# A change to a kernel

A Trainium2 kernel in raw Bass. Each change is traced through the code before it is run; then its result is given, and at the end why.

## The inputs

From the reference program:

~~~python
D_MODEL = 1024
BATCH = 1
SEQ = 256
DEPTH = 1
DEC_BATCH = 8
DEC_SEQ = 1
PAST_LEN = 2048
PAGE_SIZE = 128
MLA_HEADS = 8
Q_LORA = 256
KV_LORA = 128
QK_NOPE = 128
QK_ROPE = 64
V_HEAD = 128
ROPE_THETA = 10000.0
ATTN_SCALE = (QK_NOPE + QK_ROPE) ** -0.5
Q_BLOCK = 128
GLA_HEADS = 4
GLA_DK = 128
GLA_DV = 256
GLA_RANK = 16
GLA_TAU = 16.0
GLA_CHUNK = 64
N_MEM = 256
MEM_HEADS = 4
MEM_HEAD_DIM = 128
N_EXPERTS = 32
TOP_K = 4
D_FF = 1024
SWIGLU_LIMIT = 7.0
SWIGLU_ALPHA = 1.702
EPS = 1e-6
MLA_V_WIDTH = MLA_HEADS * V_HEAD
GLA_K_WIDTH = GLA_HEADS * GLA_DK
GLA_V_WIDTH = GLA_HEADS * GLA_DV
MEM_WIDTH = MEM_HEADS * MEM_HEAD_DIM
IN_SPLITS = (Q_LORA, KV_LORA, QK_ROPE, GLA_K_WIDTH, GLA_K_WIDTH, GLA_V_WIDTH, GLA_V_WIDTH, GLA_RANK, D_MODEL, D_MODEL)
D_IN = Q_LORA + KV_LORA + QK_ROPE + 2 * GLA_K_WIDTH + 2 * GLA_V_WIDTH + GLA_RANK + 2 * D_MODEL
kernel_name = "hybrid_mla_gla_moe_decode_step"
~~~

The reference program's inputs, by name, type and shape:

~~~text
x_prompt: float32 [1, 256, 1024]
x_sample: float32 [8, 1, 1024]
cache_kv_latent: float32 [1, 160, 128, 128]
cache_k_rope: float32 [1, 160, 128, 64]
state_gla: float32 [1, 8, 4, 128, 256]
cache_mem_k: float32 [1, 8, 256, 4, 128]
cache_mem_v: float32 [1, 8, 256, 4, 128]
page_table: int32 [8, 16]
mem_prompt: float32 [1, 256, 1024]
g_attn: float32 [1, 1024]
w_in: float32 [1, 1024, 5584]
g_q: float32 [1, 256]
g_kv: float32 [1, 128]
w_uq: float32 [1, 256, 1536]
w_uk: float32 [1, 128, 8, 128]
w_uv: float32 [1, 128, 8, 128]
w_a2: float32 [1, 16, 512]
b_a: float32 [1, 512]
g_gla: float32 [1, 256]
w_o_mla: float32 [1, 1024, 1024]
w_o_gla: float32 [1, 1024, 1024]
w_out: float32 [1, 1024, 1024]
g_mem: float32 [1, 1024]
w_mk: float32 [1, 1024, 512]
w_mv: float32 [1, 1024, 512]
g_cross: float32 [1, 1024]
w_mq: float32 [1, 1024, 512]
w_mo: float32 [1, 512, 1024]
g_ffn: float32 [1, 1024]
w_router: float32 [1, 1024, 32]
b_router: float32 [1, 32]
w_gate_up: float32 [1, 32, 1024, 2048]
b_gate_up: float32 [1, 32, 2048]
w_down: float32 [1, 32, 1024, 1024]
b_down: float32 [1, 32, 1024]
g_final: float32 [1024]
~~~

## The kernel

This version passes the check below. Parts that the changes do not touch are left out, as marked.

~~~python
from contextlib import ExitStack
import numpy as np
import concourse.bass as bass
from concourse import mybir
ALU = mybir.AluOpType
ACT = mybir.ActivationFunctionType
F32 = mybir.dt.float32
I32 = mybir.dt.int32
U32 = mybir.dt.uint32
AX = mybir.AxisListType.X
P = 128
D = 1024
KC = D // P
PROMPT, SAMPLE = 256, 8
T = PROMPT + SAMPLE
TILES = [(0, 128), (128, 128), (256, 8)]
H_MLA, NOPE, ROPE, LORA = 8, 128, 64, 128
H_GLA, DK, DV, CH = 4, 128, 256, 64
# ... lines 19 to 26 left out
ATTN_SCALE = float((NOPE + ROPE) ** -0.5)
# ... lines 28 to 34 left out
GAINS = {"g_attn": 0, "g_mem": 8, "g_cross": 16, "g_ffn": 24, "g_final": 32, "g_q": 40, "g_kv": 42, "g_gla": 43, "b_a": 45}
# ... lines 36 to 41 left out
N_CONST = sum(n for _, n in CONSTS.values())
KEPT = CONSTS["before"][0] + CONSTS["before"][1]
A_NORMED, A_TABLE = 19840, 19840 + KC * T
A_SMALL = A_TABLE + N_CONST - KEPT
MOE_END = 13352
ARENA = MOE_END + 3 * SLOT
assert A_SMALL + 896 + 1024 <= ARENA
def constants():
# ... lines 50 to 78 left out
    pick = np.zeros((8, 8, 32), f)
    for b in range(8):
        pick[b, b] = 1
# ... lines 82 to 92 stand in the diff
       + ["gg4", "gg5"] + [f"go{n}" for n in range(4)] + ["gg6", "gg7"]
       + [f"zm{c}" for c in range(8)] + [f"zg{c}" for c in range(5)] + ["spick"] + [f"zg{c}" for c in range(5, 8)]
# ... lines 95 to 97 left out
LI = {n: i for i, n in enumerate(LIN)}
# ... lines 99 to 105 stand in the diff
        + ["cwt"])
TI = {n: i for i, n in enumerate(TURN)}
RING = [("in_a", "kr"), ("uq", "qr3"), ("mk", "mk3"), ("mv", "mv1"), ("gv0", "gv3"), ("gq", "gq3"), ("gk", "gk3"), ("gv1", "gv7"),
# ... lines 109 to 112 left out
RING_SLOT = [0, 3, 1, 2, 0, 1, 2, 0, 1, 2, 0, 1, 2, 0, 1, 3, 1, 2, 0, 3, 1, 2, 0]
# ... lines 114 to 120 left out
def build(nc, ins, outs, consts, gains):
# ... lines 122 to 126 left out
    with ctx:
        sems = {}
        def S(name):
            if name not in sems:
                sems[name] = ctx.enter_context(nc.semaphore("s_" + name))
            return sems[name]
        def sb(name, n, dt=F32, p=P):
            return ctx.enter_context(nc.sbuf_tensor(name, [p, n], dt))
        B = [ctx.enter_context(nc.psum_tensor(f"bank{i}", [P, 512], F32)) for i in range(8)]
        TURN_BANKS, SCORE_BANK = [B[5], B[6]], B[7]
# ... lines 137 to 142 left out
        A = sb("arena", ARENA)
# ... lines 144 to 146 left out
        def con(name, p=P):
            o, n = CONSTS[name]
            return C[0:p, o:o + n] if o < KEPT else table[0:p, o - KEPT:o - KEPT + n]
        ident, ones = con("ident"), con("ones")
        def slot(n):
            if n < RING_SLOTS:
                return ring[:, n * SLOT:(n + 1) * SLOT]
            o = {6: MOE_END, 7: 0, 8: MOE_END + SLOT, 9: MOE_END + 2 * SLOT}[n]
            return A[:, o:o + SLOT]
        def view(o, n, b=None):
            v = A[:, o:o + n]
            return v if b is None else v.rearrange("p (a b) -> p a b", b=b)
        X = ring[:, 4 * SLOT:6 * SLOT]
# ... lines 160 to 172 left out
        def small(n, b=None):
            v = view(o[0], n, b)
            o[0] += n
# ... lines 176 to 183 stand in the diff
        KEYS_LATENT = [15408, 2048, 3072, 7328, 16432, 4160, 5184, A_SMALL + 896]
        KEYS_ROPE = [17456, 10496, 11008, 12608, 17968, 11552, 12064, 14816]
        KTl, KTr = [view(a, 1024) for a in KEYS_LATENT], [view(a, 512) for a in KEYS_ROPE]
        def both_halves(keys, at, j, rows, c, block):
            v = keys[j][rows, 32 * c:32 * c + 32]
            return bass.AP(v.tensor, v.offset, [list(v.ap[0]), [at[j + 4] - at[j], 2], [block, 8], [1, 32]])
        ukT = view(7328, 1024)
# ... lines 191 to 203 stand in the diff
        b_r = sb("b_router_sb", NE)
        def lin_bank(name):
            return B[LI[name] % 4]
        def turn_bank(name):
            return B[7] if name == "cwt" else TURN_BANKS[TI[name] % 2]
        def turn_sem(name):
# ... lines 210 to 215 stand in the diff
            eng.wait_ge(S("product_full"), LI[name] + 1)
# ... lines 217 to 221 left out
        def w_ready(eng, name):
            n = RI[name]
            eng.wait_ge(S(f"slot{RING_SLOT[n]}_loaded"), 16 * (len(before_in_slot(n)) + 1))
# ... lines 225 to 232 left out
        lat = [xview(1024 * i, 1024, 128) for i in range(4)]
        rop = [xview(4096 + 512 * i, 512) for i in range(4)]
        pv = xview(5408, 512, 128)
        o_past = xview(5920, 256, 128)
# ... lines 237 to 256 left out
        vs_tok = view(A_SMALL + 256, 256)
# ... lines 258 to 266 stand in the diff
                return [(v_tok[:, c, 512 * g:512 * g + 512], P, (0, 512))]
# ... lines 268 to 331 left out
        def hn_part(i):
            tt, g = ROWS[i]
            n = TILES[tt][1]
            src = row_bank(i)[0:n, :].rearrange("t (p k) -> t k p", k=KC)
# ... lines 336 to 339 left out
        def _(sp):
# ... lines 341 to 456 left out
            sp.wait_ge(S(f"slot{DOWN_SLOT[0]}_used"), npass * N_DOWN)
            r = GAINS["g_final"]
            sp.dma_start(g_rows, gains[r:r + KC, :].rearrange("(o c) p -> o (c p)", o=1).to_broadcast([P, D])).then_inc(S("g_rows"), 16)
            for tt, (t0, n) in enumerate(TILES):
                dst = y_prompt[0, t0:t0 + n, :] if tt < 2 else y_sample[:, 0, :]
# ... lines 462 to 464 left out
                sp.dma_start(dst, y_tok[0:n, tt, :]).then_inc(S("y_stored"), 16)
# ... lines 466 to 473 stand in the diff
            for g in range(4):
# ... lines 475 to 479 left out
            def store_state(b):
                pool.wait_ge(S("state_half"), 2 * b + 2)
# ... lines 482 to 488 stand in the diff
            pool.wait_ge(S("idx"), 2)
            pool.wait_ge(S("turn_full"), TI["m7"] + 1)
            for n in range(16):
# ... lines 492 to 494 left out
                if n == 7:
                    turned(pool, "ckvt")
                    turned(pool, "krt")
                    for tt, (t0, m) in enumerate(TILES):
                        dl = o_lat_p[0, 0, t0:t0 + m, :] if tt < 2 else o_lat_s[0, :, 0, :]
                        dr = o_rope_p[0, 0, t0:t0 + m, :] if tt < 2 else o_rope_s[0, :, 0, :]
                        pool.dma_start(dl, ckv_tok[0:m, tt, :]).then_inc(S("stored"), 16)
                        pool.dma_start(dr, kr_tok[0:m, tt, :]).then_inc(S("stored"), 16)
            for n in range(16):
# ... lines 504 to 508 left out
                if n == 7:
                    pool.wait_ge(S("mem_k_turned"), 1)
                    for a in range(4):
                        rows = slice(32 * a, 32 * a + 32)
                        pool.dma_start(o_memk_p[0, 0].rearrange("(x i) h d -> i h x d", i=32)[:, :, :, rows],
                                       mk_blocks[rows, :].rearrange("p (h x j) -> p h x j", h=H_MEM, x=8)).then_inc(S("mem_k_stored"), 16)
# ... lines 515 to 581 left out
        def _(pe):
            order = [0, 0]
            def open_bank(name):
                assert LIN[order[0]] == name, name
                order[0] += 1
                if LI[name] >= 4:
                    pe.wait_ge(S("product_out"), LI[name] - 3)
            def lin(name, parts, width, m=P):
                open_bank(name)
                for j, (l, r) in enumerate(parts):
                    mm = nc.tensor.matmul(lin_bank(name)[0:m, 0:width], l, r, start=(j == 0), stop=(j == len(parts) - 1))
                mm.then_inc(S("product_full"), 1)
            def turn(name, parts):
                assert TURN[order[1]] == name, name
                order[1] += 1
                i = TI[name]
                if i >= 2:
                    pe.wait_ge(turn_sem(name), i // 2)
                for at, src in parts:
                    k, m = src.shape[0], src.shape[-1]
                    r = src.base_partition()
                    mm = nc.tensor.transpose(turn_bank(name)[0:m, at:at + k], src, ident[r:r + k, r:r + k])
                mm.then_inc(S("turn_full"), 1)
# ... lines 605 to 652 left out
            def input_half(name, a, m, half):
# ... lines 654 to 662 left out
                if half == 1:
                    mm.then_inc(S("product_full"), 1)
# ... lines 665 to 680 left out
            for g in range(2):
# ... lines 682 to 688 stand in the diff
                turn(f"m{c}", [(128 * t, m_tok[:, t, c * P:(c + 1) * P]) for t in range(2)])
            lin_done(pe, "kr")
            lin("rotk", [(con("rot"), krT)], T)
# ... lines 692 to 700 left out
            for j in range(4):
# ... lines 702 to 707 left out
                mm.then_inc(S("product_full"), 1)
# ... lines 709 to 723 left out
            pe.wait_ge(S("q_copies"), 1)
            open_bank("qb")
            for c in range(4):
                nc.tensor.matmul(lin_bank("qb")[:, 64 * c:64 * c + 64], copies[:, P * c:P * c + P], big4[:, :, PROMPT:T], start=True, stop=True)
                mm = nc.tensor.matmul(lin_bank("qb")[:, 256 + 32 * c:288 + 32 * c], copies[:, P * c:P * c + P], q_pairs[:, :, PROMPT:T],
                                      start=True, stop=True)
# ... lines 730 to 762 stand in the diff
            past_scores(0)
            w_ready(pe, "mv")
            lin("mv0", [(memT[:, k, 0:P], w("mv", 8, 512)[:, k, :]) for k in range(KC)], 512)
# ... lines 766 to 768 left out
            open_bank("ga")
            for k in range(KC):
                rows = slice(32 * (k % 4), 32 * (k % 4) + 32)
# ... lines 772 to 791 stand in the diff
                        turn_last_rows(f"v{4 + g}", [gvT[:, 4 * g + j, T - 32:T] for j in range(4)])
                    for tt in range(2):
                        for g in range(2):
                            turn(f"v{2 * tt + g}", [(128 * j, gvT[:, 4 * g + j, P * tt:P * tt + P]) for j in range(4)])
            def values_up(h):
                w_ready(pe, "uv")
# ... lines 798 to 804 stand in the diff
                    for qb, cols in QUERY_BLOCKS:
                        nc.tensor.matmul(SCORE_BANKS[h % 2][:, cols], big4[:, h, qb * P:qb * P + P], ckvT[:, 0:(qb + 1) * P],
# ... lines 807 to 817 left out
            def unit_values(h):
# ... lines 819 to 821 left out
                nc.tensor.matmul(out[:, 0:P], ckv_tok[:, 0, :], t[:, 0, :], start=True, stop=True)
                nc.tensor.matmul(out[:, P:2 * P], ckv_tok[:, 0, :], t[:, 1, :], start=True, stop=False)
# ... lines 824 to 842 stand in the diff
                unit_turn(u)
# ... lines 844 to 848 left out
                turn_at_unit(u)
# ... lines 850 to 855 stand in the diff
                        lin_done(pe, "ol1")
# ... lines 857 to 868 left out
            def chunk_scores(tt):
# ... lines 870 to 876 left out
                mm.then_inc(S("product_full"), 1)
# ... lines 878 to 883 left out
            def chunk_products(h):
                for odd in range(2):
                    open_bank(f"kv{2 * h + odd}")
                for tt in range(2):
                    for odd in range(2):
                        rows = slice(CH * odd, CH * odd + CH)
# ... lines 890 to 913 left out
            for n in range(4):
                tt, pair = n // 2, n % 2
                open_bank(f"go{n}")
                for h in (2 * pair, 2 * pair + 1):
                    at = DV * (h % 2)
                    for odd in range(2):
                        rows = slice(CH * odd, CH * odd + CH)
# ... lines 921 to 1091 left out
            nc.tensor.matmul(ranks[:, 0:2 * NE], con("before"), take_wide[:, NE:3 * NE], start=False, stop=False)
            nc.tensor.matmul(ranks[:, 2 * NE:3 * NE], ones, take[:, 0, :], start=False, stop=True).then_inc(S("product_full"), 1)
# ... lines 1094 to 1288 left out
        def _(act):
            order = [0]
            steps = [0]
            def link(ins):
                steps[0] += 1
                ins.then_inc(S("act_step"), 1)
                act.wait_ge(S("act_step"), steps[0])
            def out(name, dst, func=ACT.Copy, m=P, width=T, src=None, **kw):
                assert LIN[order[0]] == name, name
                order[0] += 1
                lin_full(act, name)
                nc.scalar.activation(dst, lin_bank(name)[0:m, 0:width] if src is None else src, func, **kw).then_inc(S("product_out"), 1)
# ... lines 1301 to 1303 left out
            def turn_out(name, parts):
                assert TI[name] % 2 == 1, name
                act.wait_ge(S("turn_full"), TI[name] + 1)
                for dst, m, (a, b) in parts:
                    ins = nc.scalar.copy(dst, turn_bank(name)[0:m, a:b])
                ins.then_inc(S("turned_by_act"), 1)
# ... lines 1310 to 1338 left out
            for c in range(1, KC, 2):
                act.wait_ge(S("turn_full"), TI[f"m{c}"] + 1)
# ... lines 1341 to 1354 left out
                out(f"rot{j}", q_turned[:, j, :])
# ... lines 1356 to 1384 stand in the diff
            def early(*numbers):
                for n in numbers:
                    if n < len(EARLY):
                        group, c = EARLY[n][:2], int(EARLY[n][2])
# ... lines 1389 to 1402 stand in the diff
                if u == 1:
                    link(nc.scalar.activation(gb, gb, ACT.Exp, scale=-1.0))
                if u == 2:
                    nc.scalar.activation(gb, gb, ACT.Ln, bias=1.0).then_inc(S("softplus"), 1)
# ... lines 1407 to 1409 left out
                if u == 7:
                    nc.scalar.activation(ge[:, :, PROMPT:T], gla[:, :, PROMPT:T], ACT.Exp, scale=1.0 / 16).then_inc(S("decays"), 1)
# ... lines 1412 to 1414 left out
                if u == 9:
                    nc.scalar.activation(gb[:, :, 0:PROMPT], gb[:, :, 0:PROMPT], ACT.Exp, scale=-1.0 / 16).then_inc(S("k_factors"), 1)
# ... lines 1417 to 1420 left out
            def unit_exp(h):
                act.wait_ge(S("shifted"), h + 1)
                for qb, cols in QUERY_BLOCKS:
                    u = 2 * h + qb
                    ins = nc.scalar.activation(att[h % 2][:, cols], att[h % 2][:, cols], ACT.Exp, bias=nmx[:, u:u + 1],
                                               accum_out=nmx[:, 16 + u:17 + u])
# ... lines 1427 to 1429 left out
            for h in range(8):
# ... lines 1431 to 1444 left out
                for name in AT_UNIT.get(h, []):
                    i = int(name[2])
                    if name[:2] == "uv":
                        if i == 0:
                            act.wait_ge(S("mem_k_stored"), 64)
# ... lines 1450 to 1455 stand in the diff
            out("uv7", big3[:, 7, :])
            def outer_products(b):
                act.wait_ge(S(f"lat{b % 4}"), 16 * (8 + b // 4 + 1))
# ... lines 1459 to 1461 left out
                for half in range(2):
                    if b:
                        act.wait_ge(S("state_half"), 2 * b - 1 + half)
                    for h in (2 * half, 2 * half + 1):
                        ins = nc.scalar.activation(outer[half][:, DV * (h % 2):DV * (h % 2) + DV], v_wide[b % 4][:, DV * h:DV * h + DV], ACT.Copy,
                                                   scale=gkT[:, h, PROMPT + b:PROMPT + b + 1])
# ... lines 1468 to 1470 left out
            def chunk_product(n):
                h, odd = n // 2, n % 2
# ... lines 1473 to 1492 left out
            for n in range(4):
                tt, pair = n // 2, n % 2
                lin_full(act, f"go{n}")
                for j in range(2):
                    i = 2 * n + j
                    nc.scalar.activation(gla_out[:, i, 0:PROMPT], lin_bank(f"go{n}")[:, DV * j:DV * j + DV], ACT.Square,
                                         accum_out=gla_sum[:, i:i + 1]).then_inc(S("gla_squared"), 1)
# ... lines 1500 to 1505 left out
            for c in range(KC):
# ... lines 1507 to 1509 left out
                if c == 3:
                    for h in range(H_GLA):
                        if TI[f"gt{h}"] % 2:
                            act.wait_ge(S("turn_full"), TI[f"gt{h}"] + 1)
                            for j in range(2):
                                ins = nc.scalar.activation(gla_out[:, 2 * h + j, 0:PROMPT], turn_bank(f"gt{h}")[:, DV * j:DV * j + DV], ACT.Copy,
                                                           scale=gT[:, GAINS["g_gla"] + j:GAINS["g_gla"] + j + 1])
# ... lines 1517 to 1560 left out
            def probs_out(h):
                if TI[f"xp{h}"] % 2:
                    turn_out(f"xp{h}", [(xattT[h % 2].rearrange("p a b -> p (a b)"), P, (0, 512))])
# ... lines 1564 to 1677 left out
            def squares_of_rows(tt, g):
                i, n = 2 * tt + g, TILES[tt][1]
                act.wait_ge(S("sum_rows"), i + 1)
                nc.scalar.activation(y_junk[0:n, i, :], Y_BANK[tt][g][0:n, :], ACT.Square, scale=float(D ** -0.5),
                                     accum_out=y_mean[0:n, i:i + 1]).then_inc(S("sum_squared"), 1)
# ... lines 1683 to 1699 left out
        def _(dve):
            V = nc.vector
            steps = [0]
            def link(ins):
                steps[0] += 1
                ins.then_inc(S("dve_step"), 1)
                dve.wait_ge(S("dve_step"), steps[0])
            def turn_out(name, parts):
                assert TI[name] % 2 == 0, name
                dve.wait_ge(S("turn_full"), TI[name] + 1)
                for dst, m, (a, b) in parts:
                    ins = V.tensor_copy(dst, turn_bank(name)[0:m, a:b])
                ins.then_inc(S("turned_by_dve"), 1)
# ... lines 1713 to 1716 left out
            def scale_by_rms(k, src, dst, gain, nchunk, width, dim, rs, groups=1):
# ... lines 1718 to 1721 left out
                V.reciprocal(rs[:, :, 0:width], rs[:, :, 0:width]).then_inc(S("inverse"), 1)
# ... lines 1723 to 1727 left out
            def inverse_of_mean(heads):
                link(V.tensor_scalar(gla_scale[:, heads], gla_sum[:, heads], 1.0 / DV, EPS, ALU.mult, ALU.add))
                V.reciprocal(gla_scale[:, heads], gla_scale[:, heads]).then_inc(S("gla_inverse"), 1)
            def inverse_of_squares(k, dim, rs):
                dve.wait_ge(S("square_sums"), k - 1)
                link(V.tensor_scalar(rs, B[4][:, 0:T], 1.0 / dim, EPS, ALU.mult, ALU.add))
                V.reciprocal(rs, rs).then_inc(S("inverse"), 1)
# ... lines 1735 to 1737 left out
            def bc(v, shape):
                return v.to_broadcast(shape)
# ... lines 1740 to 1742 left out
            V.memset(w_a2_sb, 0.0).then_inc(S("cleared"), 1)
# ... lines 1744 to 1751 stand in the diff
                V.tensor_copy(h_T[:, c, :], X_BANK[c][:, 0:T]).then_inc(S("x_copied"), 1)
# ... lines 1753 to 1760 left out
            def input_out(name, dst):
                lin_full(dve, name)
                V.tensor_tensor(dst, lin_bank(name)[:, 0:T], rstd2[:, 0, :], ALU.mult).then_inc(S("product_out"), 1)
# ... lines 1764 to 1776 left out
            input_out("kr", krT)
# ... lines 1778 to 1784 stand in the diff
                    .then_inc(S("turned_by_dve"), 1)
# ... lines 1786 to 1790 left out
            V.tensor_tensor(krT, krT, rotk, ALU.add).then_inc(S("roped"), 1)
            scale_by_rms(4, ckvT[:, None, :], ckvT[:, None, :], "g_kv", 1, T, LORA, rstd)
            def turn_keys(n):
                j = n % 4
                if n >= 8:
                    dve.wait_ge(S("past_scores"), 1)
                dve.wait_ge(S(f"lat{j}"), 16 * (n // 4 + 1))
                V.transpose(KTl[n % 8], flat(lat[j]))
                dve.wait_ge(S(f"rope{j}"), 16 * (n // 4 + 1))
                V.transpose(KTr[n % 8], rop[j]).then_inc(S("keys_turned"), 1)
            turn_keys(0)
# ... lines 1802 to 1808 stand in the diff
            link(V.tensor_tensor(q_turned, q_turned, bc(con("sin")[:, None, :], [P, 4, T]), ALU.mult))
            V.tensor_tensor(q_pairs, q_pairs, q_turned, ALU.add).then_inc(S("roped"), 1)
# ... lines 1811 to 1813 left out
            V.tensor_tensor(own_lat[:, :, 0:8], big4[:, :, PROMPT:T].rearrange("p h b -> p b h"), bc(ckvT[:, PROMPT:T, None], [P, 8, 8]), ALU.mult)\
                .then_inc(S("q_sample"), 1)
            for odd in range(2):
                half = slice(64 * odd, 64 * odd + 64)
                V.tensor_tensor(own_rope[half, :, odd:8:2], q_pairs[half, :, PROMPT:T].rearrange("p j b -> p b j"),
# ... lines 1819 to 1865 stand in the diff
                    dve.wait_ge(S("turn_full"), TI[f"pt{h - 2}"] + 1)
# ... lines 1867 to 1885 left out
            def recurrence_step(u):
# ... lines 1887 to 1892 left out
                if u in (6, 7):
                    dve.wait_ge(S("cumulated"), 4)
                    for h in (2 * u - 12, 2 * u - 11):
                        bh = gb[:, h, 0:PROMPT].rearrange("p (c t) -> p c t", c=NCH)
                        V.tensor_tensor(gtmp[:, h, 0:PROMPT].rearrange("p (c t) -> p c t", c=NCH), bc(bh[:, :, CH - 1:CH], [P, NCH, CH]), bh,
                                        ALU.subtract).then_inc(S("to_chunk_end"), 1)
# ... lines 1899 to 1916 left out
            unit_scores(1)
# ... lines 1918 to 1928 stand in the diff
                    lin_done(dve, "mk3")
                    V.transpose(mk_blocks, flat(memk)).then_inc(S("mem_k_turned"), 1)
                if h % 2 and h < 7:
                    unit_scores(h + 1)
                    unit_scores(h + 2)
                    unit_probs(h + 1)
# ... lines 1935 to 1940 stand in the diff
                t = PROMPT + b
# ... lines 1942 to 1959 left out
            V.tensor_tensor(AT3, AT3, bc(con("upto")[:, None, :], [P, 8, CH]), ALU.mult).then_inc(S("gla_scores"), 1)
# ... lines 1961 to 2077 left out
                V.tensor_scalar(xs_stat[:, 0:1], xshift[:, 8:9], -1.0, None, ALU.mult).then_inc(S("product_out"), 1)
# ... lines 2079 to 2269 left out
    arrays, ins = {}, []
# ... lines 2271 to 2274 left out
    rows = np.concatenate([np.ascontiguousarray(inputs[name]).reshape(-1, P) for name in GAINS])
# ... lines 2276 to 2284 left out
~~~

## The check

Each version is built for the chip and then run in the instruction-level simulator with its race detector on. The run must end, and the outputs must be finite and agree with the reference within bounds. A version can fail by a data race, a semaphore race, a deadlock, NaN or inf, wrong values, a read of memory that it has not written, or a refusal by the build. The simulator fills memory that was never written with NaN and refuses most reads of bytes that still belong to an earlier tile.

## Change 1, to the kernel above

~~~diff
--- before.py
+++ after.py
@@ -82,11 +82,11 @@
     put("pick", pick.reshape(8, 256))
     return c
 EARLY = [f"gv{c}" for c in range(4)] + [f"gq{h}" for h in range(4)] + [f"gk{h}" for h in range(4)] + [f"gv{c}" for c in range(4, 8)]
-AT_UNIT = {0: ["pv0"], 2: ["pv1"], 3: ["ol0"], 4: ["pv2"], 6: ["pv3"], 7: ["ol1"] + [f"uv{h}" for h in range(7)]}
-TURN_AT_UNIT = {1: ["P1_0", "P1_1"], 2: ["P1_2", "P1_3"], 7: [f"v{n}" for n in (4, 5, 0, 1, 2, 3)]}
+AT_UNIT = {0: ["pv0"], 2: ["pv1", "pw0", "pw1"], 3: ["ol0"], 4: ["pv2"], 6: ["pv3"], 7: ["ol1"] + [f"uv{h}" for h in range(7)]}
+TURN_AT_UNIT = {1: ["pm0", "pm1"], 7: [f"v{n}" for n in (4, 5, 0, 1, 2, 3)]}
 LIN = (["cq0", "cq1", "ckv", "kr", "rotk", "mk0"]
        + [f"qn{h}" for h in range(8)] + [f"qr{j}" for j in range(4)] + [f"rot{j}" for j in range(4)]
-       + [f"ql{h}" for h in range(8)] + ["mk1", "qb", "own0", "own1", "rep0", "rep1", "mk2", "mk3", "mv0", "mv1"]
+       + [f"ql{h}" for h in range(8)] + ["mk1", "qb", "own0", "own1", "mk2", "mk3", "mv0", "mv1"]
        + ["ga"] + EARLY[0:2] + [f"la{h}" for h in range(4)]
        + [n for h in range(8) for n in EARLY[2 + 2 * h:4 + 2 * h] + AT_UNIT.get(h, []) + [f"att{h}"]]
        + ["uv7", "gg0", "A0", "A1", "gg1", "gg2"] + [f"kv{n}" for n in range(4)] + ["gg3"] + [f"kv{n}" for n in range(4, 8)]
@@ -99,7 +99,7 @@
 NORM_CHUNKS = {3: 2, 4: 1, 1: 1}
 BY_CHUNK = ()
 TURN = (["gains0", "gains1", "uk0", "uk1"] + [f"m{c}" for c in range(8)]
-        + ["ckvt", "krt"] + [f"P0_{c}" for c in range(4)]
+        + ["ckvt", "krt"]
         + [n for h in range(8) for n in [f"pt{h}"] + TURN_AT_UNIT.get(h, [])]
         + ["ko0", "ko1"] + [f"gt{h}" for h in range(4)]
         + ["xp0", "xp1", "xm", "xp2", "xp3"]
@@ -176,8 +176,7 @@
             return v
         cq, ckvT, krT, rotk = small(2 * T, T), small(T), small(T), small(T)
         rstd = small(T, T)
-        past_max = small(4, 2)
-        past_bias, past_sum, past_own, past_inv = (small(2) for _ in range(4))
+        past_stat, past_bias = small(4), small(2)
         ckv_tok, kr_tok = small(384, 128), small(192, 64)
         gla_sum, gla_scale = small(9), small(9)
         assert o[0] <= 14816
@@ -191,13 +190,19 @@
         mk_blocks = view(7328, 1024)
         own_lat, own_rope = (view(18480 + 256 * i, 256).rearrange("p (b k) -> p b k", k=32) for i in range(2))
         copies = view(1024, 512)
-        own_rows = view(19248, 256, 128)
-        pages = view(19504, 24)
-        idx = A[:, 19528:19544].bitcast(U32).rearrange("p (i b) -> p i b", i=2)
-        past = slot(3).rearrange("p (g n) -> p g n", g=2)
-        q_blocks = past[:, 1, :].rearrange("p (g n) -> p g n", g=2)[:, :, 0:768].rearrange("p g (c j k) -> p g c j k", c=6, j=4)
-        PAST_BANKS = [B[4], B[5], B[6], B[7]]
-        exps = view(19728, 4)
+        own_scores = view(19248, 64)
+        page_numbers, pages = view(19504, 16), view(19520, 16)
+        idx = A[:, 19536:19568].bitcast(U32).rearrange("p (r i b) -> p r i b", r=2, i=2)
+        q_blocks = slot(3)[:, 0:1536].rearrange("p (c b n) -> p c b n", c=6, b=8)
+        past = [slot(3)[:, 1536:2048], slot(3)[:, 0:512]]
+        past_turned = slot(3)[:, 512:1024]
+        past_wide = slot(3)[:, 2048:4096].rearrange("p (k n) -> p k n", n=32)
+        PAST_BANK = [B[4], B[7]]
+        past_row = view(A_SMALL + 896, 1024)
+        row_maxima, row_sums_of, joint_max, joint_part, joint_total, joint_weight = (
+            past_row[0:1, a:a + n] for a, n in ((0, 256), (256, 256), (512, 64), (576, 320), (896, 64), (0, 256)))
+        past_weight, own_spread, own_weight = view(14816, 2), view(14820, 64), view(14884, 64)
+        head_pattern, past_pick = view(14948, 32), view(14980, 64, 32)
         w_r, w_ga, w_a2_sb = view(A_SMALL, 256), view(A_SMALL + 256, 128), view(A_SMALL + 384, 512)
         ga = view(18816, T)
         w_ga_wide = view(A_SMALL + 256, 144)
@@ -210,6 +215,13 @@
             return S("turned_by_dve" if TI[name] % 2 == 0 else "turned_by_act")
         def turned(eng, name):
             eng.wait_ge(turn_sem(name), TI[name] // 2 + 1)
+        def wide_past_queries(a):
+            rows = slice(32 * a, 32 * a + 32)
+            bank = lin_bank("qb")[rows, :]
+            pairs = [(q_blocks[rows, 0:4, :, 8 * a:8 * a + 8], bank[:, 0:256].rearrange("p (c h b) -> p c b h", c=4, b=8))]
+            for odd in range(2):
+                pairs.append((q_blocks[rows, 4:6, :, 8 * a + odd:8 * a + 8:2], bank[:, 256 + 64 * odd:320 + 64 * odd].rearrange("p (c j b) -> p c b j", c=2, b=8)))
+            return pairs
         def lin_done(eng, name):
             eng.wait_ge(S("product_out"), LI[name] + 1)
         def lin_full(eng, name):
@@ -258,9 +270,9 @@
         v_wide = [slot(3)[:, 1024 * i:1024 * i + 1024] for i in range(4)]
         v_rows = nc.dram_tensor("v_rows", (SAMPLE, H_GLA * DV), F32, kind="Internal").ap()
         def row_parts(name):
-            if name[0] == "P":
-                c = int(name[3])
-                return [(past[:, 1, 512 * c:512 * c + 512], P, (0, 512))]
+            if name[0:2] == "pm":
+                g = int(name[2])
+                return [(row_maxima[:, P * g:P * g + P], 1, (0, P)), (row_sums_of[:, P * g:P * g + P], 1, (P, 2 * P))]
             n = int(name[1])
             c, g = n // 2, n % 2
             if n < 4:
@@ -466,8 +478,12 @@
             sp.wait_ge(S("y_stored"), 48)
         @block.gpsimd
         def _(pool):
-            pool.dma_start(pages[0:16, 0:8].bitcast(I32), page_table.rearrange("b j -> j b"), allow_slow_non_contiguous=True)\
+            pool.dma_start(page_numbers[0:16, 0:8].bitcast(I32), page_table.rearrange("b j -> j b"), allow_slow_non_contiguous=True)\
                 .then_inc(S("pages_loaded"), 16)
+            for b in range(8):
+                j, g = b % 4, b // 4
+                pool.dma_start(page_numbers[4 * j:4 * j + 4, 8 + 4 * g:12 + 4 * g].bitcast(I32), page_table[b].rearrange("(m k) -> k m", m=4),
+                               allow_slow_non_contiguous=True).then_inc(S("pages_loaded"), 16)
             pool.wait_ge(S("x_loaded"), 48)
             pool.dma_start(w_ga.rearrange("p (c n) -> p c n", c=KC), w_cols(w_in, C_GA, 16)).then_inc(S("small_loaded"), 16)
             pool.wait_ge(S("cleared"), 2)
@@ -482,7 +498,7 @@
                 pool.dma_start(o_state_s[0, b].rearrange("h k v -> k h v"), st_buf[b % NST]).then_inc(S(f"state_out{b % NST}"), 16)
             def gather_past(n, with_rope):
                 j = n % 4
-                off = bass.IndirectOffsetOnAxis(ap=idx[:, n // 4 % 2, 4 * (n // 8) + j:4 * (n // 8) + j + 1], axis=0)
+                off = bass.IndirectOffsetOnAxis(ap=idx[:, 0 if with_rope else 1, n // 4 % 2, 4 * (n // 8) + j:4 * (n // 8) + j + 1], axis=0)
                 pool.indirect_dma_start(lat[j].rearrange("p a b -> p (a b)"), None, lat_rows, off).then_inc(S(f"lat{j}"), 16)
                 if with_rope:
                     pool.indirect_dma_start(rop[j], None, rope_rows, off).then_inc(S(f"rope{j}"), 16)
@@ -682,7 +698,7 @@
                 turn(f"uk{g}", [(128 * j, wuk[:, (4 * g + j) * 128:(4 * g + j + 1) * 128]) for j in range(4)])
             pe.wait_ge(S("pages"), 1)
             pe.wait_ge(S("const_loaded"), 16)
-            nc.tensor.matmul(SCORE_BANK[:, 0:8], con("spread", 16), pages[0:16, 8:16], start=True, stop=True).then_inc(S("page_rows"), 1)
+            nc.tensor.matmul(SCORE_BANK[:, 0:16], con("spread", 16), pages[0:16, :], start=True, stop=True).then_inc(S("page_rows"), 1)
             norm(3, squares, 2, T)
             pe.wait_ge(S("mem_scaled"), 1)
             for c in range(KC):
@@ -730,33 +746,22 @@
             mm.then_inc(S("product_full"), 1)
             pe.wait_ge(S("q_sample"), 3)
             for g in range(2):
-                lin(f"own{g}", [(v[:, 4 * g:4 * g + 4, :].rearrange("p b k -> p (b k)"), ones[:, 0:1]) for v in (own_lat, own_rope)], 1)
+                lin(f"own{g}", [(ones[:, 0:1], v[:, 4 * g:4 * g + 4, :].rearrange("p b k -> p (b k)")) for v in (own_lat, own_rope)], P, 1)
             turned(pe, "ckvt")
-            for g in range(2):
-                open_bank(f"rep{g}")
-                for j in range(4):
-                    mm = nc.tensor.matmul(lin_bank(f"rep{g}")[32 * j:32 * j + 32, 0:P], con("pick", 8)[:, 32 * (4 * g + j):32 * (4 * g + j) + 32],
-                                          ckv_tok[0:8, 2, :], start=True, stop=True)
-                mm.then_inc(S("product_full"), 1)
             def past_scores(g):
                 pe.wait_ge(S("keys_turned"), 8 * g + 8)
+                rows = slice(0, P)
                 for c in range(6):
                     for j in range(4):
-                        for a in range(4):
-                            rows = slice(32 * a, 32 * a + 32)
-                            keys = both_halves(KTl, KEYS_LATENT, j, rows, c, 128) if c < 4 else both_halves(KTr, KEYS_ROPE, j, rows, c - 4, 64)
-                            mm = nc.tensor.matmul(PAST_BANKS[a][32 * j:32 * j + 32, :].rearrange("p (i t k) -> p i t k", i=2, t=8),
-                                                  q_blocks[rows, g, c, j, :], keys, start=(c == 0), stop=(c == 5))
+                        keys = both_halves(KTl, KEYS_LATENT, j, rows, c, 128) if c < 4 else both_halves(KTr, KEYS_ROPE, j, rows, c - 4, 64)
+                        mm = nc.tensor.matmul(PAST_BANK[g][32 * j:32 * j + 32, :].rearrange("p (i t k) -> p i t k", i=2, t=8),
+                                              q_blocks[:, c, 4 * g + j, :], keys, start=(c == 0), stop=(c == 5))
                 mm.then_inc(S("past_scores"), 1)
             def early(*numbers):
                 for n in numbers:
                     if n < len(EARLY):
                         group, at = [("gv0", 0), ("gq", 4), ("gk", 8), ("gv1", 12)][n // 4]
                         project([EARLY[n]], group, 8, 512, n_T, first=128 * (n - at))
-            def turn_probs(g):
-                pe.wait_ge(S("past_exp"), g + 1)
-                for c in range(4):
-                    turn(f"P{g}_{c}", [(128 * t, past[:, g, 512 * c + 128 * t:512 * c + 128 * t + 128]) for t in range(4)])
             lin_done(pe, "qb")
             turned(pe, "krt")
             project(["mk2", "mk3"], "mk", 8, 512, memT, NMEM, first=2 * P)
@@ -772,20 +777,16 @@
                 mm = nc.tensor.matmul(lin_bank("ga")[rows, 0:T], w_ga_wide[:, 16 * k:16 * k + 32], n_T[:, k, :], start=(k < 4), stop=(k >= 4))
             mm.then_inc(S("product_full"), 1)
             early(0)
-            pe.wait_ge(S("past_copied"), 4)
             past_scores(1)
             early(1)
             lin_done(pe, "mk3")
-            pe.wait_ge(S("past_copied"), 8)
-            turn_probs(0)
             lin_done(pe, "ga")
             for h in range(H_GLA):
                 lin(f"la{h}", [(w_a2_sb[:, 128 * h:128 * h + 128], ga)], T)
             def turn_at_unit(u):
-                if u in (1, 2):
-                    pe.wait_ge(S("past_exp"), 2)
-                    for c in (2 * u - 2, 2 * u - 1):
-                        turn(f"P1_{c}", [(128 * t, past[:, 1, 512 * c + 128 * t:512 * c + 128 * t + 128]) for t in range(4)])
+                if u == 1:
+                    for g in range(2):
+                        turn(f"pm{g}", [(P * i, past_stat[:, 2 * g + i:2 * g + i + 1]) for i in range(2)])
                 if u == 7:
                     lin_done(pe, "gv7")
                     for g in range(2):
@@ -798,7 +799,7 @@
                 lin(f"uv{h}", [(w("uv", 1, 1024)[:, 0, 128 * h:128 * h + 128], big2[:, h, :])], T)
             def pair_scores(k):
                 if k == 0:
-                    pe.wait_ge(S("past_copied"), 8)
+                    pe.wait_ge(S("past_exp"), 2)
                 else:
                     pe.wait_ge(S("scores_read"), 2 * k)
                 for h in (2 * k, 2 * k + 1):
@@ -824,19 +825,24 @@
                 nc.tensor.matmul(out[:, P:2 * P], ckv_tok[:, 1, :], t[:, 2, :], start=False, stop=True).then_inc(S("product_full"), 1)
             def past_values(i):
                 open_bank(f"pv{i}")
-                turned(pe, f"P{i // 2}_2")
-                turned(pe, f"P{i // 2}_3")
-                for j in range(4):
-                    pe.wait_ge(S(f"lat{j}"), 16 * (5 + i))
+                pe.wait_ge(S("past_spread"), i // 2 + 1)
+                for a in range(4):
+                    pe.wait_ge(S(f"lat{a}"), 16 * (5 + i))
                 for t in range(8):
-                    a = 1024 * (i % 2) + 128 * t
-                    for j in range(4):
-                        mm = nc.tensor.matmul(lin_bank(f"pv{i}")[32 * j:32 * j + 32, 0:128], past[:, i // 2, a + 32 * j:a + 32 * j + 32],
-                                              lat[j][:, t, :], start=(t == 0), stop=(t == 7))
+                    for a in range(4):
+                        mm = nc.tensor.matmul(lin_bank(f"pv{i}")[32 * a:32 * a + 32, 0:128], past_wide[:, 4 * (8 * (i % 2) + t) + a, :],
+                                              lat[a][:, t, :], start=(t == 0), stop=(t == 7))
                 mm.then_inc(S("product_full"), 1)
+            def past_weights():
+                pe.wait_ge(S("past_joined"), 1)
+                open_bank("pw0")
+                for g in range(2):
+                    mm = nc.tensor.matmul(lin_bank("pw0")[:, g:g + 1], joint_weight[:, P * g:P * g + P], ones[0:1, 0:1], start=True, stop=True)
+                mm.then_inc(S("product_full"), 1)
+                lin("pw1", [(ones[0:1, 0:8], own_weight[0:1, :])], 64, 8)
             def past_out(g):
                 pe.wait_ge(S("o_past"), g + 1)
-                lin(f"ol{g}", [(o_past[:, g, :], ident.rearrange("p (j k) -> p j k", k=32)[:, :, 0:8])], 32)
+                lin(f"ol{g}", [(o_past[:, g, :], past_pick[:, g, :]), (ckv_tok[0:8, 2, :], own_spread[0:8, 32 * g:32 * g + 32])], 32)
             pair_scores(0)
             for u in range(8):
                 early(2 + 2 * u)
@@ -850,6 +856,8 @@
                 for name in AT_UNIT.get(u, []):
                     if name[:2] == "pv":
                         past_values(int(name[2]))
+                    elif name == "pw0":
+                        past_weights()
                     elif name == "ol0":
                         past_out(0)
                     elif name[:2] == "uv":
@@ -1356,29 +1364,23 @@
             for h in range(H_MLA):
                 out(f"ql{h}", big4[:, h, :])
             out("mk1", memk[:, 1, :], width=NMEM)
+            lin_full(act, "qb")
+            act.wait_ge(S("q_copies"), 2)
+            act.wait_ge(S("q_sample"), 3)
+            for dst, src in wide_past_queries(2) + wide_past_queries(3):
+                ins = nc.scalar.copy(dst, src)
+            ins.then_inc(S("q_sample"), 1)
             order[0] += 1
             lin_done(act, "qb")
             for g in range(2):
-                out(f"own{g}", past_max[:, g, 1:2], width=1)
-            for g in range(2):
-                out(f"rep{g}", own_rows[:, g, :], width=P)
+                out(f"own{g}", own_scores[0:1, 32 * g:32 * g + 32].rearrange("p (j h) -> p j h", h=8), scale=ATTN_SCALE,
+                    src=lin_bank(f"own{g}")[0:1, 0:P].rearrange("p (j k) -> p j k", k=32)[:, :, 0:8])
             def past_exp(g):
                 act.wait_ge(S("past_bias"), g + 1)
-                nc.scalar.activation(past_own[:, g:g + 1], past_max[:, g, 1:2], ACT.Exp, bias=past_bias[:, g:g + 1], scale=ATTN_SCALE)
-                nc.scalar.activation(past[:, g, :], past[:, g, :], ACT.Exp, bias=past_bias[:, g:g + 1], scale=ATTN_SCALE,
-                                     accum_out=past_sum[:, g:g + 1]).then_inc(S("past_exp"), 1)
-            def probs_out(g):
-                for c in range(4):
-                    if TI[f"P{g}_{c}"] % 2:
-                        turn_out(f"P{g}_{c}", [(past[:, g, 512 * c:512 * c + 512], P, (0, 512))])
-            def past_scores_out(g):
-                act.wait_ge(S("past_scores"), g + 1)
-                for a in range(4):
-                    dst = past[:, g, :].rearrange("p (x a k) -> p a x k", a=4, k=32)[:, a]
-                    nc.scalar.copy(dst, PAST_BANKS[a][:].rearrange("p (x k) -> p x k", k=32)).then_inc(S("past_copied"), 1)
+                nc.scalar.activation(past[g], PAST_BANK[g][:], ACT.Exp, bias=past_bias[:, g:g + 1], scale=ATTN_SCALE,
+                                     accum_out=past_stat[:, 2 * g + 1:2 * g + 2]).then_inc(S("past_exp"), 1)
             for h in (2, 3):
                 out(f"mk{h}", memk[:, h, :], width=NMEM)
-            past_scores_out(0)
             past_exp(0)
             out("mv0", memv[:, 0, :], width=512)
             out("mv1", memv[:, 1, :], width=512)
@@ -1389,14 +1391,15 @@
                         dst = {"gv": gvT, "gq": gqT, "gk": gkT}[group]
                         out(EARLY[n], dst[:, c, :], scale=float(DK ** -0.5) if group == "gq" else 1.0)
             out("ga", ga)
-            past_scores_out(1)
             early(0)
             early(1)
-            probs_out(0)
+            past_exp(1)
             for h in range(4):
                 out(f"la{h}", gla[:, h, :], ACT.Identity, bias=gT[:, GAINS["b_a"] + h:GAINS["b_a"] + h + 1])
-            past_exp(1)
             def decay_step(u):
+                if u == 4:
+                    act.wait_ge(S("past_shifted"), 1)
+                    nc.scalar.activation(joint_part, joint_part, ACT.Exp).then_inc(S("past_exp"), 1)
                 if u == 0:
                     lin_done(act, "la3")
                     link(nc.scalar.activation(gb, gla, ACT.Abs))
@@ -1450,6 +1453,10 @@
                         out(name, big3[:, i, :])
                     elif name[:2] == "pv":
                         out(name, pv[:, i, :], width=P)
+                    elif name == "pw0":
+                        out(name, past_weight, width=2)
+                    elif name == "pw1":
+                        out(name, own_spread[0:8, :], m=8, width=64)
                     elif name == "ol0":
                         past_rows_out(0)
                 out(f"att{h}", big2[:, h, 0:PROMPT], width=PROMPT)
@@ -1744,8 +1751,8 @@
             dve.wait_ge(S("units_loaded"), 16)
             V.tensor_copy(copies.rearrange("p (c a k) -> p c a k", c=4, a=4), bc(ident.rearrange("p (c o k) -> p c o k", c=4, o=1), [P, 4, 4, 32]))\
                 .then_inc(S("q_copies"), 1)
-            dve.wait_ge(S("pages_loaded"), 16)
-            V.tensor_copy(pages[0:16, 8:16], pages[0:16, 0:8].bitcast(I32)).then_inc(S("pages"), 1)
+            dve.wait_ge(S("pages_loaded"), 144)
+            V.tensor_copy(pages[0:16, :], page_numbers[0:16, :].bitcast(I32)).then_inc(S("pages"), 1)
             turn_out("gains0", [(gT[:, 0:32], P, (0, 32))])
             for c in range(KC):
                 dve.wait_ge(S("x_gained"), c + 1)
@@ -1778,7 +1785,7 @@
             turn_out("uk0", [(ukT[:, 0:512], P, (0, 512))])
             dve.wait_ge(S("page_rows"), 1)
             for i in range(2):
-                V.tensor_scalar(idx[:, i, :], SCORE_BANK[:, 0:8], con("within")[:, i:i + 1], 2.0, ALU.add, ALU.mult).then_inc(S("idx"), 1)
+                V.tensor_scalar(idx[:, :, i, :], SCORE_BANK[:, 0:16].rearrange("p (r b) -> p r b", r=2), con("within")[:, i:i + 1], 2.0, ALU.add, ALU.mult).then_inc(S("idx"), 1)
             for c in range(0, KC, 2):
                 dve.wait_ge(S("turn_full"), TI[f"m{c}"] + 1)
                 V.tensor_scalar(memT[:, c, :], turn_bank(f"m{c}")[:, 0:NMEM], gT[:, GAINS["g_mem"] + c:GAINS["g_mem"] + c + 1], None, ALU.mult)\
@@ -1802,7 +1809,8 @@
             turn_keys(1)
             turn_out("ckvt", [(flat(ckv_tok)[:, 0:256], P, (0, 256)), (ckv_tok[0:8, 2, :], 8, (256, 384))])
             lin_full(dve, "qr3")
-            link(V.memset(q_blocks, 0.0))
+            V.memset(q_blocks, 0.0).then_inc(S("q_copies"), 1)
+            dve.wait_ge(S("q_copies"), 2)
             turn_keys(2)
             lin_done(dve, "rot3")
             V.tensor_tensor(q_pairs, q_pairs, bc(con("cos")[:, None, :], [P, 4, T]), ALU.mult)
@@ -1819,47 +1827,70 @@
                                 bc(krT[half, PROMPT:T, None], [64, 8, 4]), ALU.mult).then_inc(S("q_sample"), 1)
             lin_done(dve, "mk1")
             lin_full(dve, "qb")
-            for g in range(2):
-                V.tensor_copy(q_blocks[:, g, 0:4, :, 0:8], lin_bank("qb")[:, 0:256].rearrange("p (c h b) -> p c b h", c=4, b=8)[:, :, 4 * g:4 * g + 4, :])
-                for odd in range(2):
-                    ins = V.tensor_copy(q_blocks[:, g, 4:6, :, odd:8:2],
-                                        lin_bank("qb")[:, 256 + 64 * odd:320 + 64 * odd].rearrange("p (c j b) -> p c b j", c=2, b=8)[:, :, 4 * g:4 * g + 4, :])
-            ins.then_inc(S("product_out"), 1)
+            for dst, src in wide_past_queries(0) + wide_past_queries(1)[:2]:
+                V.tensor_copy(dst, src)
+            dve.wait_ge(S("q_sample"), 4)
+            V.tensor_copy(*wide_past_queries(1)[2]).then_inc(S("product_out"), 1)
             for n in range(4, 8):
                 turn_keys(n)
             V.tensor_tensor(n_T, n_T, bc(rstd2, [P, KC, T]), ALU.mult).then_inc(S("normed"), 1)
-            def past_offset(g):
-                lin_done(dve, f"own{g}")
-                dve.wait_ge(S("past_maxed"), g + 1)
-                link(V.tensor_reduce(past_bias[:, g:g + 1], past_max[:, g, :], AX, ALU.max, negate=True))
-                V.tensor_scalar(past_bias[:, g:g + 1], past_bias[:, g:g + 1], ATTN_SCALE, None, ALU.mult).then_inc(S("past_bias"), 1)
-            def probs_out(g):
-                for c in range(4):
-                    if TI[f"P{g}_{c}"] % 2 == 0:
-                        turn_out(f"P{g}_{c}", [(past[:, g, 512 * c:512 * c + 512], P, (0, 512))])
-            def past_total(g):
+            def past_maximum(g):
+                dve.wait_ge(S("past_scores"), g + 1)
+                link(V.tensor_reduce(past_stat[:, 2 * g:2 * g + 1], PAST_BANK[g][:], AX, ALU.max))
+                V.tensor_scalar(past_bias[:, g:g + 1], past_stat[:, 2 * g:2 * g + 1], -ATTN_SCALE, None, ALU.mult).then_inc(S("past_bias"), 1)
+            def past_spread(g):
                 dve.wait_ge(S("past_exp"), g + 1)
-                link(V.tensor_tensor(past_sum[:, g:g + 1], past_sum[:, g:g + 1], past_own[:, g:g + 1], ALU.add))
-                V.reciprocal(past_inv[:, g:g + 1], past_sum[:, g:g + 1]).then_inc(S("past_inv"), 1)
+                if g:
+                    lin_full(dve, "pv1")
+                link(V.transpose(past_turned, past[g]))
+                for j in range(4):
+                    rows = slice(32 * j, 32 * j + 32)
+                    ins = V.tensor_copy(past_wide[rows, :, 8 * j:8 * j + 8], past_turned[rows, :].rearrange("p (k h) -> p k h", h=8))
+                ins.then_inc(S("past_spread"), 1)
+                dve.wait_ge(S("past_spread"), g + 1)
+            def over_blocks(v):
+                return v.rearrange("p (x a h) -> p x h a", a=4, h=8)
+            def per_block(v):
+                return v.rearrange("p (x a h) -> p x a h", a=4, h=8)
+            def joint(v):
+                return bc(v.rearrange("p (x o h) -> p x o h", o=1, h=8), [1, 8, 4, 8])
+            def past_join():
+                turned(dve, "pm0")
+                turned(dve, "pm1")
+                lin_done(dve, "own1")
+                link(V.tensor_scalar(row_maxima, row_maxima, ATTN_SCALE, None, ALU.mult))
+                link(V.tensor_reduce(joint_max.rearrange("p (x h) -> p x h", h=8), over_blocks(row_maxima), AX, ALU.max))
+                link(V.tensor_tensor(joint_max, joint_max, own_scores[0:1, :], ALU.max))
+                V.tensor_tensor(per_block(joint_part[:, 0:256]), per_block(row_maxima), joint(joint_max), ALU.subtract)
+                V.tensor_tensor(joint_part[:, 256:320], own_scores[0:1, :], joint_max, ALU.subtract).then_inc(S("past_shifted"), 1)
+            def past_weights():
+                dve.wait_ge(S("past_exp"), 3)
+                link(V.tensor_tensor(row_sums_of, row_sums_of, joint_part[:, 0:256], ALU.mult))
+                link(V.tensor_reduce(joint_total.rearrange("p (x h) -> p x h", h=8), over_blocks(row_sums_of), AX, ALU.add))
+                link(V.tensor_tensor(joint_total, joint_total, joint_part[:, 256:320], ALU.add))
+                link(V.reciprocal(joint_total, joint_total))
+                for g in range(2):
+                    V.tensor_tensor(joint_weight[:, P * g:P * g + P].rearrange("p (a j h) -> p j a h", a=4, j=4), per_block(joint_part[:, 0:256])[:, 4 * g:4 * g + 4],
+                                    joint(joint_total)[:, 4 * g:4 * g + 4], ALU.mult)
+                V.tensor_tensor(own_weight[0:1, :], joint_part[:, 256:320], joint_total, ALU.mult).then_inc(S("past_joined"), 1)
+                V.tensor_reduce(head_pattern, ident.rearrange("p (j e) -> p e j", j=4), AX, ALU.add)
             def past_out(g):
                 lin_done(dve, f"pv{2 * g + 1}")
-                dve.wait_ge(S("past_inv"), g + 1)
-                link(V.scalar_tensor_tensor(out=o_past[:, g, :], in0=own_rows[:, g, :], scalar=past_own[:, g:g + 1], in1=pv[:, 2 * g, :],
-                                            op0=ALU.mult, op1=ALU.add))
-                link(V.tensor_tensor(o_past[:, g, :], o_past[:, g, :], pv[:, 2 * g + 1, :], ALU.add))
-                V.tensor_scalar(o_past[:, g, :], o_past[:, g, :], past_inv[:, g:g + 1], None, ALU.mult).then_inc(S("o_past"), 1)
-            def past_maximum(g):
-                dve.wait_ge(S("past_copied"), 4 * g + 4)
-                V.tensor_reduce(past_max[:, g, 0:1], past[:, g, :], AX, ALU.max).then_inc(S("past_maxed"), 1)
+                if g == 0:
+                    lin_done(dve, "pw1")
+                    for i in range(2):
+                        V.tensor_scalar(past_pick[:, i, :], head_pattern, past_weight[:, i:i + 1], None, ALU.mult)
+                    V.tensor_tensor(own_spread[0:8, :].rearrange("p (b h) -> p b h", h=8), own_spread[0:8, :].rearrange("p (b h) -> p b h", h=8),
+                                    bc(ident[0:8, 0:8, None], [8, 8, 8]), ALU.mult)
+                V.tensor_tensor(o_past[:, g, :], pv[:, 2 * g, :], pv[:, 2 * g + 1, :], ALU.add).then_inc(S("o_past"), 1)
+            V.memset(past_wide, 0.0)
             for n in range(8, 12):
                 turn_keys(n)
             past_maximum(0)
-            past_offset(0)
             for n in range(12, 16):
                 turn_keys(n)
-            probs_out(0)
             past_maximum(1)
-            past_offset(1)
+            past_spread(0)
             def unit_scores(h):
                 dve.wait_ge(S("scores"), h + 1)
                 if h >= 2:
@@ -1918,11 +1949,12 @@
             unit_probs(0)
             unit_probs(1)
             for h in range(8):
-                if h == 3:
-                    past_total(0)
-                    past_total(1)
                 if h in (3, 7):
                     past_out(h // 7)
+                if h == 3:
+                    past_spread(1)
+                if h == 2:
+                    past_weights()
                 unit_turned(h)
                 if h == 0:
                     dve.wait_ge(S("past_scores"), 2)
@@ -1935,6 +1967,8 @@
                     unit_probs(h + 2)
                 recurrence_step(2 * h)
                 rows_of_unit(h)
+                if h == 1:
+                    past_join()
                 recurrence_step(2 * h + 1)
             def sample_step(b):
                 st = st_buf[b % NST]
~~~

### Trace

**Step 1. Inventory.**
- Tables: LIN loses `rep0`, `rep1` and gains `pw0`, `pw1` in unit 2. TURN loses eight `P*` names and gains `pm0`, `pm1`.
- Buffers: `past_stat`, `own_scores`, `page_numbers`, a larger `idx`, slot 3 recut, `PAST_BANK = [B[4], B[7]]`, `past_row` at A_SMALL+896, weights at 14816..15044.
- Helpers: `wide_past_queries`, and `row_parts` for `pm`.
- Pool: eight more page DMAs; `idx` is selected by `with_rope`.
- PE: 16-column page matmul, transposed `own`, K=128 `past_scores`, `pm` turns, new `past_values`, `past_weights` and `past_out`.
- ACT: half of the query copies, Exp straight from PSUM, a third `past_exp` increment.
- DVE: maximum, spread, join, weights, combination.

**Step 2. Page numbers.** Nine DMAs give 16+128 = 144, which is the DVE wait. For b=5, j=1 and g=1: partitions 4..7, columns 12..15, element (k,m) = page 4m+k of batch 5. Over b=0..7 all 16 partitions and columns 8..15 are written, so the copy of `page_numbers[0:16, :]` reads nothing unwritten. `idx` needs 2·2·8 = 32 words and has 19536..19568, below A_NORMED. Whether left-out code uses 19544..19568 cannot be seen.

**Step 3. Queries.** `q_blocks` is 6·8·32 = 1536 words. The copy for quadrant a writes columns 8a..8a+7; shapes are [32,4,8,8] on both sides, then [32,2,8,4]. Is the memset ordered? It raises `q_copies` to 2; DVE and ACT both wait for 2. ACT waits `q_sample` 3 and raises it to 4, and DVE waits 4 before the copy that increments `product_out`. So PE's wait for 3 can be met only by DVE's three increments, and its `lin_done(pe, "qb")` covers both engines. No cycle: DVE's three increments precede its qb work.

**Step 4. Shared bank.** ACT reads bank `qb` in quadrants 2 and 3 while DVE reads 0 and 1. The Trainium skill's PSUM page says collisions are per bank and quadrant, and different quadrants ran clean. Legal.

**Step 5. Scores.** Output rows are 32j..32j+31, with K=128 and 2·8·32 = 512 columns, one bank. Row 32j+8a+h takes only quadrant a's keys because the other query columns are zero. Each j is its own quadrant, so the starts do not disturb one another. B[4] is not a `lin` or turn bank, and `past_scores(1)` goes to B[7], so dropping the `past_copied` wait leaves no overwrite. `pair_scores(0)` waits `past_exp` 2, after DVE's reduction (through `past_bias`) and ACT's read.

**Step 6. Slot 3.** `past[0]` is 1536..2048, outside `q_blocks`. `past[1]` is 0..512, written after `past_bias` 2 and so after `past_scores` 2. `past_turned` 512..1024 is written after `past_maximum(1)`. `past_wide` is 2048..4096; its memset follows `lin_full(dve, "qr3")`, the last use of `uq`. Links lie between it and the spread copies. The second spread waits `lin_full(dve, "pv1")`.

**Step 7. Values layout.** After the 32×32 transpose, partition 32j+y, column 32(8i+t)+8a+h holds the probability for batch 4g+j. Viewed as (k h), k = 4(8i+t)+a, the index in `past_values`. Lat[a], partition 32j+y, was gathered from `page_numbers[4j+y//8, 8+4g+a]`, which is page 4a+y//8 of batch 4g+j. The keys of quadrant a, partition 32a+y, are the same page and place. Output row 32a+8j+h. They agree for i=0, 1 and 3; the waits 16·(5+i) are four key gathers plus i+1.

**Step 8. Own scores.** `own{g}` is now [1,128] with the ones stationary. ACT picks heads 0..7 of each 32 and scales. Columns 8..31 of `own_lat` were stationary input in the passing code too; their clearing is left out. They are discarded here.

**Step 9. Turns.** TI: ckvt 12, krt 13, pt0 14, pt1 15, pm0 16, pm1 17, pt2 18, pt3 19. Before, pt2 was 22 and pt3 25; parity is kept everywhere. `pm0` goes to DVE and `pm1` to ACT through the unit rows (bodies left out; they served `P1_0` and `P1_1`). The source [128,1] gives a row [1,128] at 0 and at 128, matching `row_parts`. The sums are complete, because PE passed `past_exp` 2 in `pair_scores(0)`.

**Step 10. Joining.** `past_row` aliases KTl[7], last read by `past_scores(1)`, which precedes the turns on PE. Column 128g+32j+8a+h is viewed as (x a h), x=4g+j. The reduction over a gives 64 values, as many as `own_scores`. `joint_weight` reuses 0..256 only after `row_maxima` was subtracted. Its order (a j h) equals the value rows. Each dependent DVE pair has a `link`; the two subtractions write disjoint parts and the last signals.

**Step 11. Deadlock?** PE in unit 2 waits `past_joined`; DVE at h=2 waits `past_exp` 3; ACT gives it in `decay_step(4)`, waiting `past_shifted` from DVE at h=1. If ACT ran `decay_step(4)` after `out("pw0")`, this would be a cycle. The line numbering puts the `AT_UNIT` loop directly before `out(att)` and then `out("uv7")`, so the decay calls come before that loop. `past_join` waits for `pm1` and `own1`, both issued earlier. The exact ACT call order in 1431 to 1444 is left out; nothing printed makes a step before `decay_step(4)` depend on DVE after `past_weights`.

**Step 12. Output.** `pw0` yields [128,2] from K=1 matmuls; `pw1` yields [8,64]. `past_out` at h=3 waits `lin_done` for `pv1` and `pw1`. `past_pick` = (e == p%32) times the weight, and the own part is masked by batch with `ident`. `ol{g}` column 8j+h sums over a and adds the own row. Normalisation is exp(rowmax−joint)/total, consistent with the unnormalised row sums. `past_weight` at 14816 through `past_pick`'s end at 15044 lie in KEYS_ROPE[7], free after `past_scores(1)`; another tenant in left-out views cannot be excluded.

**Step 13. Bank rotation.** Indices drop by two from `mk2` on and return after `pw1`. `mk3` (35) shares bank 3 with `qb` (31) and waits `product_out` 32, which is qb's. ACT's `past_exp(0)` before `mv0` needs keys 8..11 and `past_scores(0)`, neither of which needs `mv0`.

**Step 14. Forecast.** No fault was found. The riskiest access is the rewrite of `past_wide` under PE's reads, closed by `lin_full(dve, "pv1")`. Next is the unit-2 handshake, closed by the decay step preceding the `AT_UNIT` loop. The remaining doubt is the arena overlaps and ACT order in unseen lines. A pass is expected.

Verdict before the run: it passes the check (chance of passing: 77 in 100).

### Result

The version failed with a data race.

~~~text
RaceCondition: Single-core race (core 0)
READ(arena) without proper synchronization with prior op WRITE(arena) which is Activation instruction #70, but this READ is only synchronized with Activation instructions through #65.
Prior Instruction I-4513 : ACT Activation wait:S[s_product_full]>=40 out=[dt.float32@arena_set+10496:[[25640, 128], [1, 264]]] in=[dt.float32@bank3_set:[[512, 128], [1, 264]], 0, 1, 0] func=ActivationFunctionType.Copy  update:S[s_product_out]++1
Current Instruction I-1404 :  PE Matmult out=[dt.float32@bank7_set+16384:[[512, 32], [1, 512]]] in=[dt.float32@arena_set+10496:[[25640, 128], [1056, 2], [64, 8], [1, 32]], dt.float32@ring_set+13472:[[24576, 128], [1, 32]]] start_tensor_calc=False stop_tensor_calc=False tile_size=(128, 32) tile_position=(0, 32) 
~~~

## Trying a fix

The prior instruction waits `s_product_full` >= 40, so it is index 39 of `LIN`, `gv0`. From bank 3, ACT copies it to 264 columns at arena 10496. The current instruction is PE's `past_scores(1)`: bank 7, rows from 32, and step 1056 = `KEYS_ROPE[5]` - `KEYS_ROPE[1]`, reading keys at 10496. `gvT` shares those bytes. PE issues `early(0)` before `past_scores(1)`, so ACT can store `gv0` over live keys. Formerly `past_scores_out(1)` waited `past_scores` 2 before ACT's `early(0)`. The change deleted that call and put `past_exp(1)` after both copies. ACT must again wait `past_scores` 2 before the first `gvT` store; one wait there also protects `gv1`. Guarding the reads on PE would not save the keys.

~~~diff
--- before.py
+++ after.py
@@ -1392,4 +1392,5 @@
                         out(EARLY[n], dst[:, c, :], scale=float(DK ** -0.5) if group == "gq" else 1.0)
             out("ga", ga)
+            act.wait_ge(S("past_scores"), 2)
             early(0)
             early(1)
~~~

The wait orders both `gvT` stores after every key read. It closes no cycle: `gv0` needs `product_out` 36, already given before ACT reaches the wait, and DVE needs only `past_scores` 1 and the gathers for the last keys. `past_exp(1)` keeps its place. The `past_scores` total and arena space are unchanged. The remaining risk is a second fault hidden by this early stop, in aliases or ACT order on unprinted lines, so a pass is likely but not certain. Chance of passing: 77 in 100.

The patched version failed with a data race.

~~~text
RaceCondition: Single-core race (core 0)
READ(arena) without proper synchronization with prior op WRITE(arena) which is DVE instruction #147, but this READ is only synchronized with DVE instructions through #146.
Prior Instruction I-5523 : DVE TensorReduce out=[dt.float32@arena_set+14948:[[25640, 128], [1, 32]]] in=[dt.float32@consts_sb_set:[[449, 128], [1, 32], [32, 4]]] op=AluOpType.add axis=AxisListType.X 
Current Instruction I-5532 : DVE TensorScalarPtr wait:S[s_product_out]>=57 out=[dt.float32@arena_set+14980:[[25640, 128], [1, 32]]] in=[dt.float32@arena_set+14948:[[25640, 128], [1, 32]], dt.float32@arena_set+14816:[[25640, 128], [1, 1]]] op0=AluOpType.mult reverse0=False op1=AluOpType.bypass reverse1=False apply_transpose=False is_tensor_scalar_addr=False is_scalar_tensor_tensor=False is_tensor_tensor_scan=False negate_second_output=False 
~~~

### A second try, on top of the first

The run shows that the first fault is gone: the arena 10496 race is no longer reported, and a second one that it hid now shows. DVE instruction #147, the `TensorReduce`, writes `head_pattern` at 14948 as the last line of DVE's `past_weights`. It follows the multiply that raises `past_joined` and raises nothing itself. In `past_out(0)`, the first `tensor_scalar` into `past_pick` at 14980 reads it after waiting `s_product_out` >= 57, which is `pw1`, index 56. That chain goes back through PE to `past_joined`, which covers DVE only through #146. Program order does not make a same-engine read after write safe, as the Trainium skill's VectorE page states. The change's unlinked reduction lacks a completion wait; `link` supplies it, after `past_joined`, so PE need not wait for it.

~~~diff
--- before.py
+++ after.py
@@ -1875,5 +1875,5 @@
                                     joint(joint_total)[:, 4 * g:4 * g + 4], ALU.mult)
                 V.tensor_tensor(own_weight[0:1, :], joint_part[:, 256:320], joint_total, ALU.mult).then_inc(S("past_joined"), 1)
-                V.tensor_reduce(head_pattern, ident.rearrange("p (j e) -> p e j", j=4), AX, ALU.add)
+                link(V.tensor_reduce(head_pattern, ident.rearrange("p (j e) -> p e j", j=4), AX, ALU.add))
             def past_out(g):
                 lin_done(dve, f"pv{2 * g + 1}")
~~~

`link` raises `dve_step` at the reduction and DVE waits for that count, so both `past_pick` instructions read finished data. `link` counts its own steps, so later totals follow, and DVE waits only for itself, so no cycle arises. The other printed dependent pairs in the join, spread and output code have a link or a semaphore wait. The remaining risk is a third fault later in the run, in arena aliases or loads of slot 3 governed by unprinted lines. Chance of passing: 80 in 100.

The patched version passed the check.

The run confirms both patches together under the race detector; the patched version was not run on a chip. They cure both faults. ACT gives up storing `gv0` during `past_scores(1)`, and DVE waits until the reduction is complete. In try 1, "put `past_exp(1)` after both copies" is wrong, since it stood after them already. The store of `gv1` needed no new wait, since PE issues `early(1)` after `past_scores(1)`.

## Why change 1 failed

Two rules decide the case, both from the Trainium skill. Its overview says that the engines are independent and that unsynchronised access to the same memory is a hazard, so reused bytes need a semaphore path from the last reader to the new writer. Before the change, ACT's wait for `past_scores` 2, inside `past_scores_out(1)`, was that path. On a chip the scores could have been computed with value data (not run).

The second rule, from its VectorE page, is that a DVE instruction reading what an earlier one wrote is not made safe by program order; it needs a completion wait or an explicit drain. `head_pattern` is new in the change, so no earlier line protected it. The page's measured stale reads are between consecutive instructions, and one intervening DVE instruction removed them; this fault is shown by the race detector, not by a wrong value.

The trace in hindsight. Step 5 stopped short. Its "leaves no overwrite" holds for PE's dropped `past_copied` wait and the banks B[4] and B[7]. The wait that mattered was ACT's own: the score matmuls also read SBUF keys, and step 5 did not ask who next writes those bytes. Step 1 noted ACT's "Exp straight from PSUM" but never listed the wait deleted with `past_scores_out(1)`.

Steps 10 and 12 did ask about key buffers, but only for the new views over `KEYS_LATENT[7]` and `KEYS_ROPE[7]`; older tenants of the other key slots went unchecked. Step 10's "Each dependent DVE pair has a `link`" was false: the second run showed that nothing, in printed or left-out lines, made DVE wait for the `head_pattern` reduction before `past_out(0)` read it. Step 13 placed `past_exp(0)` before `mv0` and did not go on to ACT's `early(0)`, whose nearest remaining score dependence is group 0.

The exact address of `gvT` is not printed. The printed code still showed the warning: ACT's wait for `past_scores` 2 stood before `early(0)` and vanished, and `past_exp(1)`, which waits for it indirectly, comes after both early writes.

To carry over. When a PSUM evacuation is removed, treat its semaphore wait as possibly guarding SBUF too: list every buffer the awaited matmuls read, and check that each later write into those bytes, on any engine, is still ordered after those matmuls. Then check that an instruction placed after a function's last signal has a completion wait or, if its reader is on the same engine, an explicit drain before that reader.
